# A change to a kernel

A Trainium2 kernel in raw Bass. Each change is traced through the code before it is run; then its result is given, and at the end why.

## The inputs

From the reference program:

~~~python
D_MODEL = 1024
BATCH = 1
SEQ = 512
DEPTH = 2
GRID_W = 64
Q_BLOCK = 128
NORM_EPS = 1e-6
ROPE_THETA = 10000.0
HY_D = 256
HY_ORDER = 2
HY_EMB = 33
HY_BANDS = (HY_EMB - 1) // 2
HY_FILTER_HIDDEN = 64
HY_DECAY_TARGET = 1e-2
HY_FAST_DECAY_PCT = 0.3
HY_SLOW_DECAY_PCT = 1.5
GQA_HEADS = 8
GQA_KV_HEADS = 2
GQA_HEAD_DIM = 64
MLA_HEADS = 4
MLA_Q_RANK = 256
MLA_KV_RANK = 128
MLA_NOPE_DIM = 64
MLA_ROPE_DIM = 32
MLA_V_DIM = 64
D_MIX = HY_D + GQA_HEADS * GQA_HEAD_DIM + MLA_HEADS * MLA_V_DIM
D_FF = 2816
IN_SPLITS = ((HY_ORDER + 1) * HY_D, GQA_HEADS * GQA_HEAD_DIM, GQA_KV_HEADS * GQA_HEAD_DIM,
             GQA_KV_HEADS * GQA_HEAD_DIM, MLA_Q_RANK, MLA_KV_RANK, MLA_ROPE_DIM)
D_IN = 1952
kernel_name = 'hybrid_hyena_gqa_mla_encoder'
F32 = jnp.float32
~~~

The reference program's inputs, by name, type and shape:

~~~text
x: float32 [1, 512, 1024]
mix_pre_norm: float32 [2, 1024]
w_in: float32 [2, 1024, 1952]
hy_conv_w: float32 [2, 3, 768]
hy_conv_b: float32 [2, 768]
hy_filt_w1: float32 [2, 33, 64]
hy_filt_b1: float32 [2, 64]
hy_filt_freq1: float32 [2, 64]
hy_filt_w2: float32 [2, 64, 64]
hy_filt_b2: float32 [2, 64]
hy_filt_freq2: float32 [2, 64]
hy_filt_w3: float32 [2, 64, 1024]
hy_skip: float32 [2, 2, 256]
gqa_q_norm: float32 [2, 64]
gqa_k_norm: float32 [2, 64]
mla_q_a_norm: float32 [2, 256]
mla_w_uq: float32 [2, 256, 384]
mla_kv_a_norm: float32 [2, 128]
mla_w_ukv: float32 [2, 128, 512]
hy_out_norm: float32 [2, 256]
gqa_out_norm: float32 [2, 512]
mla_out_norm: float32 [2, 256]
w_out: float32 [2, 1024, 1024]
mix_post_norm: float32 [2, 1024]
ffn_pre_norm: float32 [2, 1024]
w_up: float32 [2, 1024, 5632]
ffn_conv_w: float32 [2, 3, 5632]
ffn_conv_b: float32 [2, 5632]
w_down: float32 [2, 2816, 1024]
ffn_post_norm: float32 [2, 1024]
~~~

## The kernel

This version passes the check below. Parts that the changes do not touch are left out, as marked.

~~~python
from contextlib import ExitStack
import concourse.bass as bass
import numpy as np
from concourse import mybir
F32 = mybir.dt.float32
F32R = mybir.dt.float32r
ACT = mybir.ActivationFunctionType
ALU = mybir.AluOpType
AX = mybir.AxisListType
P = 128
DM, T, DEPTH = 1024, 512, 2
DC = DM // P
# ... lines 13 to 15 left out
HD, HEMB, HHID = 256, 33, 64
GH, GKV, GD = 8, 2, 64
MH, MQR, MKVR, MN, MR, MV = 4, 256, 128, 64, 32, 64
MD = MN + MR
DFF = 2816
FC = DFF // P
D_IN = 3 * HD + GH * GD + 2 * GKV * GD + MQR + MKVR + MR
NF = T // 2
WIN = -(-D_IN // P)
C_Q = 3 * HD // P
C_K = C_Q + GH * GD // P
C_V = C_K + 1
# ... lines 28 to 39 left out
PM = {}
# ... lines 41 to 52 left out
class Chain:
    def __init__(self, eng, sem):
        self.eng, self.sem, self.n = eng, sem, 0
    def do(self, ins):
        ins.then_inc(self.sem, 1)
        self.n += 1
    def join(self):
        self.eng.wait_ge(self.sem, self.n)
def build(nc, a, out):
    ctx = ExitStack()
    with ctx:
        def sb(name, shape, dt=F32, scope=ctx):
            return scope.enter_context(nc.sbuf_tensor(name, shape, dt))
        def sem(name):
            return ctx.enter_context(nc.semaphore(name))
        xT = sb("xT", [P, DC, T])
        raw = sb("raw", [P, 2, ITEM * P])
        wh = sb("wh", [P, 2, ITEM * P], F32R)
        wl = sb("wl", [P, 2, ITEM * P], F32R)
# ... lines 72 to 78 stand in the diff
        rr = sb("rr", [P, 2, T])
        sq = sb("sq", [P, 2, T])
        acc = sb("acc", [P, T])
        yt = sb("yt", [P, 2, T])
        pad = sb("pad", [P, 2, T + 2])
        cv = sb("cv", [P, 2, T])
        pm = sb("pm", [P, DEPTH * PML])
        h2 = sb("h2", [P, T + 4])
        w3 = sb("w3", [P, DEPTH, 4 * HD])
        eps = sb("eps", [P, 1])
        nm = sb("nm", [P, 2, TC])
        den = sb("den", [P, 2, 2, TC])
# ... lines 91 to 116 left out
        qf = sb("qf", [P, GH // 2, T])
        ka = sb("ka", [P, GKV, T], F32R)
        kb = sb("kb", [P, GKV, T], F32R)
        vg = sb("vg", [P, TC, GKV * GD])
# ... lines 121 to 152 left out
                ukl = sb("ukl", [P, T], F32R, s2)
            yh = sb("yh", [P, DC, T], F32R, s)
            yl = sb("yl", [P, DC, T], F32R, s)
            mkf = sb("mkf", [P, MH, T], F32, s)
            mv = sb("mv", [P, TC, MH * MV], F32, s)
            probT1 = sb("probT1", [P, TC, T], F32, s)
            qpe = sb("qpe", [P, T], F32, s)
            krs = sb("krs", [P, T], F32, s)
        probT = [probT0[:], probT1[:], uc[:, 2:6, :]]
        ysave = probT0
        groot = [rbc[:], cv[:, 1, :], rbc[:]]
        ps = ctx.enter_context(nc.psum_tensor("ps", [P, 8, T], F32))
# ... lines 165 to 171 stand in the diff
                "ysq", "ysq_used", "ycopy", "stat_post", "rms_post", "t_ready",
                "evac", "conv1", "conv_done", "nsq", "nstat", "nstd", "nrm", "nperm", "roped", "vtr", "vcopy", "khi", "klo",
                "fc_mm", "fc_done", "fd_mm", "fd_copy", "fd_done",
                "ha_mm", "hu_copy", "he_mm", "ho_mm", "he_copy", "h_prod", "hc_mm", "h_done",
                "q2hi", "q2lo", "s_tile", "nmax", "p_ready", "pt_tile", "pt_act", "pt_dve", "pv", "den_inv", "inv_wide",
                "inv_tile", "inv_copy", "y_pair", "q_roped",
                "mhi", "mlo", "b7_full", "b7_free",
                "gsq", "gsq_used", "gstat", "gstd", "y_norm", "ygh", "ygl",
                "f_evac", "f_conv1", "f_conv", "f_gelu", "f_prod", "f_hi", "f_lo",
                "o_tr", "o_copy", "dve_self", "act_self"):
            S[name] = sem(name)
        dve_self = S["dve_self"]
        block = ctx.enter_context(nc.Block())
        def one(w, lay):
            return w[bass.ds(lay, 1)]
        SQ_BANKS = [(2, 6), (0, 1)]
        STAT_BANK = [0, 2]
# ... lines 189 to 194 stand in the diff
        B7_SECOND = {1: 2, 3: 4, 5: 5, 6: 6, 7: 8}
        B7_FIRST[7] = 7
        B7_STAT = 5
        HEADS = GH + MH
        PAIRS = HEADS // 2
        SCALE = MD ** -0.5
        @block.sync
        def _(sp):
            tok = a["x"].rearrange("b (c p) d -> p (b c) d", p=P)
            sp.dma_start(ident[:], a["c_ident"]).then_inc(S["ident_in"], 16)
            w_in = a["w_in"].rearrange("l (c p) n -> l p c n", p=P)
            w_out = a["w_out"].rearrange("l (c p) n -> l p c n", p=P)
            w_up = a["w_up"].rearrange("l (c p) n -> l p c n", p=P)
            w_down = a["w_down"].rearrange("l (c p) n -> l p c n", p=P)
            def item(lay, n, src, tiles=ITEM, cols=P):
                slot = item.slot
                item.slot = 1 - slot
                sp.wait_ge(S["lo_ready"], lay * ITEMS + n + 1)
# ... lines 213 to 218 stand in the diff
            x_quarter(0)
            sp.dma_start(zT[:], a["c_z"]).then_inc(S["fconst_in"], 16)
            sp.dma_start(fw1[:], a["hy_filt_w1"].rearrange("l k n -> k l n")).then_inc(S["fconst_in"], 16)
            for i, n in enumerate(("hy_filt_b1", "hy_filt_freq1", "hy_filt_b2", "hy_filt_freq2")):
                sp.dma_start(fst[i:i + 1, :], a[n].rearrange("(o l) n -> o (l n)", o=1)).then_inc(S["fconst_in"], 16)
            x_quarter(1)
            x_quarter(2)
            item(0, 0, w_in[0:1, :, :, 0:P])
            x_quarter(3)
            sp.wait_ge(S["const_ok"], 1)
            for l in range(DEPTH):
                at = slice(l * HHID, (l + 1) * HHID)
                sp.dma_start(fw2[at, at], a["hy_filt_w2"][l]).then_inc(S["fw2_in"], 16)
            stage = pstage[:].rearrange("p (l t) n -> p t l n", t=3)
            g0 = PM["g_out"]
            rows = [(PM["mix_pre"], 0, a["mix_pre_norm"]), (PM["hy_w"], 0, a["hy_conv_w"].rearrange("l k n -> l (k n)")),
# ... lines 235 to 239 left out
                    (0, 1, a["ffn_conv_w"][:, 0, :]), (2 * FC, 1, a["ffn_conv_w"][:, 1, :]),
                    (0, 2, a["ffn_conv_w"][:, 2, :]), (2 * FC, 2, a["ffn_conv_b"])]
            for row, tile, v in rows:
                sp.dma_start(stage[row:row + v.shape[1] // P, tile, :, :],
                             v.rearrange("l (k p) -> k l p", p=P)).then_inc(S["par_in"], 16)
            for n, m in (("gqa_q_norm", "gq"), ("gqa_k_norm", "gk")):
                for half in range(2):
                    sp.dma_start(stage[PM[m]:PM[m] + 1, 0, :, half * GD:(half + 1) * GD],
                                 a[n].rearrange("(o l) n -> o l n", o=1)).then_inc(S["par_in"], 16)
            item(0, 1, w_in[0:1, :, :, P:2 * P])
            for l in range(DEPTH):
# ... lines 251 to 257 stand in the diff
            for lay in range(DEPTH):
                sp.wait_ge(S["x_new"], lay * 2 * DC + DC)
                sp.dma_start(win[:], a["c_win"]).then_inc(S["filt_in"], 16)
                for i in range(2, 4):
                    item(lay, i, w_in[bass.ds(lay, 1), :, :, i * P:(i + 1) * P])
                sp.dma_start(TF[:], a["c_tf"]).then_inc(S["tab_in"], 16)
                sp.dma_start(TI[:], a["c_ti"]).then_inc(S["tab_in"], 16)
# ... lines 265 to 273 stand in the diff
                    sp.dma_start(uqr[:, c, 0:MH * MN].rearrange("p (h n) -> p h n", h=MH), uq[c, :, :, 0:MN]
                                 ).then_inc(S["mla_in"], 16)
                    for half in range(2):
                        at, n0 = MH * (MN + half * MR // 2), MN + half * MR // 2
                        sp.dma_start(uqr[:, c, at:at + MH * MR // 2].rearrange("p (h n) -> p h n", h=MH),
                                     uq[c, :, :, n0:n0 + MR // 2]).then_inc(S["mla_in"], 16)
                uk = a["mla_w_ukv"][lay].rearrange("p (h two n) -> two p h n", h=MH, two=2)
                for two in range(2):
                    sp.dma_start(ukr[:, two * MH * MN:(two + 1) * MH * MN].rearrange("p (h n) -> p h n", h=MH), uk[two]
                                 ).then_inc(S["mla_in"], 16)
                for i in range(2):
                    item(lay, I_OUT + i, w_out[bass.ds(lay, 1), :, :, i * P:(i + 1) * P])
                sp.wait_ge(S["evac"], lay * WIN + WIN)
                for half in range(2):
                    to, src = MN + half * MR // 2, MN + (1 - half) * MR // 2
                    sp.dma_start(krs[to:to + MR // 2, :], kr[src:src + MR // 2, :]).then_inc(S["kr_in"], 16)
                for i in range(2, 4):
                    item(lay, I_OUT + i, w_out[bass.ds(lay, 1), :, :, i * P:(i + 1) * P])
                sp.wait_ge(S["roped"], lay * 6 + 6)
                for hh in range(MH):
                    sp.dma_start(mkf[MN:MD, hh, :], kr[MN:MD, :]).then_inc(S["mk_in"], 16)
                sp.wait_ge(S["q_roped"], lay + 1)
                for hh in range(MH):
                    for half in range(2):
                        to, src = MN + half * MR // 2, (half * MH + hh) * MR // 2
                        sp.dma_start(mqf[to:to + MR // 2, hh, :], qpe[src:src + MR // 2, :]).then_inc(S["mq_in"], 16)
# ... lines 300 to 314 left out
            for c in range(0, DC, 2):
                cols = slice(c * P, (c + 2) * P)
                sp.wait_ge(S["o_copy"], c + 2)
                sp.dma_start(res[:, :, cols], xout[:, :, cols]).then_inc(S["out_sem"], 16)
            sp.wait_ge(S["out_sem"], 16 * (DC // 2))
        @block.gpsimd
        def _(pool):
# ... lines 322 to 334 left out
            def add(lay, b):
                for c in range(1, DC):
                    pool.wait_ge(S["t_ready"], (lay * 2 + b) * DC + c + 1)
                    nc.gpsimd.tensor_tensor(xT[:, c, :], xT[:, c, :], tb[:, c, :], ALU.add).then_inc(S["x_new"], 1)
# ... lines 339 to 342 left out
            for lay in range(DEPTH):
# ... lines 344 to 346 left out
                def q_lo(h):
                    half = h % 2
                    rows, other = slice(half * GD, (half + 1) * GD), slice((1 - half) * GD, (2 - half) * GD)
                    pool.wait_ge(S["q2hi"], lay * GH + h + 1)
                    nc.gpsimd.tensor_tensor(q2[other, half, :], qf[rows, h // 2, :], q2[rows, half, :].bitcast(F32),
# ... lines 352 to 366 left out
                add(lay, 0)
# ... lines 368 to 370 left out
                add(lay, 1)
        @block.scalar
        def _(act):
# ... lines 374 to 380 left out
            def inverse_root(dst, tmp, src, width, bias=True):
                if bias:
                    C.do(A(tmp, src, ACT.Ln, bias=eps[:, 0:1], scale=1.0 / width))
                else:
                    C.do(A(tmp, src, ACT.Ln))
                C.join()
                return A(dst, tmp, ACT.Exp, scale=-0.5 if bias else -1.0)
# ... lines 388 to 411 left out
            def post(lay, b):
                act.wait_ge(S["stat_post"], lay * 2 + b + 1)
                inverse_root(rr[:, 0, :], std[:], ps[:, STAT_BANK[b], :], DM).then_inc(S["rms_post"], 1)
# ... lines 415 to 435 left out
            for lay in range(DEPTH):
# ... lines 437 to 444 left out
                def squares(i, src):
# ... lines 446 to 450 left out
                    A(sq[:, k % 2, :], src, ACT.Square).then_inc(S["nsq"], 1)
                def root(k, width):
                    if k:
                        act.wait_ge(S["nrm"], lay * 7 + k)
                    act.wait_ge(S["nstat"], lay * 7 + k + 1)
                    inverse_root(rr[:, 0, :], std[:], ps[:, ROOT_BANK[k], :], width).then_inc(S["nstd"], 1)
                def khi():
                    act.wait_ge(S["roped"], lay * 6 + 5)
                    for kv in range(GKV):
                        rows = slice(kv * GD, (kv + 1) * GD)
                        for half in range(2):
                            A(ka[half * GD:(half + 1) * GD, kv, :], cv[rows, 0, :], ACT.Copy, scale=GD ** -0.5).then_inc(S["khi"], 1)
                def q_hi(h):
                    rows = slice((h % 2) * GD, (h % 2 + 1) * GD)
                    if h >= 2:
                        act.wait_ge(S["s_tile"], lay * 4 * HEADS + 4 * (h - 1))
                    A(q2[rows, h % 2, :], qf[rows, h // 2, :], ACT.Copy).then_inc(S["q2hi"], 1)
                def filt_copy(k):
# ... lines 469 to 471 left out
                    A(yt[:, 0, :], ps[:, 4 + 2 * (k % 2), :], ACT.Copy).then_inc(S["fd_copy"], 1)
# ... lines 473 to 481 left out
                for t in range(WIN):
# ... lines 483 to 487 left out
                    if 0 <= i < C_Q:
                        conv1(i)
                    if C_Q <= i < C_K:
                        squares(i, qf[:, i - C_Q, :])
                    if i == C_K:
                        squares(i, cv[:, 0, :])
# ... lines 494 to 497 left out
                    if C_Q <= t - 2 <= C_K:
                        root(t - 2 - C_Q, GD)
# ... lines 500 to 510 left out
                    if t == C_K + 4:
# ... lines 512 to 515 left out
                        act.wait_ge(S["mla_in"], (lay + 1) * 16 * 8)
                        for dst, src in ((uqh, uqr), (ukh, ukr)):
                            A(dst[:], src[:], ACT.Copy).then_inc(S["mhi"], 1)
                act.wait_ge(S["h_done"], lay * 2 + 2)
                act.wait_ge(S["nrm"], lay * 7 + 6)
                A(cqh[:], cq[:], ACT.Copy).then_inc(S["mhi"], 1)
                def group_square(k):
                    g = 0 if k < 2 else 1 if k < 6 else 2
                    src, _, _, c0 = GROUPS[g]
                    if k >= 2:
                        act.wait_ge(S["gsq_used"], lay * DC + k - 1)
                    A(sq[:, k % 2, :], src[:, k - c0, :], ACT.Square).then_inc(S["gsq"], 1)
                def group_root(g):
# ... lines 529 to 531 left out
                    inverse_root(groot[g], cv[:, 0, :], ps[:, 7, :], GROUPS[g][2] * P).then_inc(S["gstd"], 1)
                    act.wait_ge(S["gstd"], lay * 3 + g + 1)
                def group_hi(g):
                    src, _, n, c0 = GROUPS[g]
                    for c in range(n):
                        act.wait_ge(S["y_norm"], lay * DC + c0 + c + 1)
                        A(yh[:, c0 + c, :], src[:, c, :], ACT.Copy).then_inc(S["ygh"], 1)
# ... lines 539 to 551 left out
                def inv_wide(p):
# ... lines 553 to 555 left out
                    A(std[:].rearrange("p (c h d) -> p h c d", c=TC, h=2), inv[:].unsqueeze(3).to_broadcast([P, 2, TC, GD]),
                      ACT.Copy).then_inc(S["inv_wide"], 1)
                def inv_copy(p):
# ... lines 559 to 561 left out
                    A(rr[:, p % 2, :], ps[:, 4, :], ACT.Copy).then_inc(S["inv_copy"], 1)
# ... lines 563 to 566 left out
                for h in range(HEADS):
# ... lines 568 to 584 left out
                    if h == 1:
                        act.wait_ge(S["nrm"], lay * 7 + 7)
# ... lines 587 to 626 left out
                for j in range(FC):
                    r = lay * FC + j
                    def tap(k):
                        act.wait_ge(S["f_evac"], r * 2 + k + 1)
                        A(cv[:, k, :], pad[:, k, 1:T + 1], ACT.Identity,
# ... lines 632 to 638 left out
                    A(gact[:], cv[:, 0, :], ACT.Gelu_apprx_tanh).then_inc(S["f_gelu"], 1)
# ... lines 640 to 660 left out
        def _(pe):
            mm = nc.tensor.matmul
            def filt_layer(k):
                w, x = (fw1[:].rearrange("k l n -> k (l n)"), zT[:]) if k == 0 else (fw2[:], h1[:])
                mm(ps[:, 6, :], w, x, start=True, stop=True).then_inc(S["f_mm"], 1)
# ... lines 666 to 690 left out
            def x_stat(q):
                pe.wait_ge(S["xsq_used"], q * DC + DC)
                mm(ps[:, SQ_BANKS[q % 2][0], :], ones[:], acc[:], start=True, stop=True).then_inc(S["xstat"], 1)
            def stat_post(lay, b):
                pe.wait_ge(S["ysq_used"], (lay * 2 + b + 1) * (DC - 1))
                pe.wait_ge(S["ycopy"], (lay * 2 + b) * 4 + 4)
                bank = STAT_BANK[b]
                mm(ps[:, bank, :], ones[:], acc[:], start=True, stop=False)
                pe.wait_ge(S["ysq"], (lay * 2 + b + 1) * DC)
                mm(ps[:, bank, :], ones[:], sq[:, (DC - 1) % 2, :], start=False, stop=True).then_inc(S["stat_post"], 1)
            def tiles(lay, n, slot, bank, tile_n, rh, rl, k0, start, stop, cols=P, gate=None, ks=None):
# ... lines 702 to 704 left out
                for k in ks or range(tile_n):
# ... lines 706 to 710 left out
                    mm(ps[0:cols, bank, :], w_hi, x_hi, start=start and k == 0, stop=False)
                    mm(ps[0:cols, bank, :], w_hi, x_lo, start=False, stop=False)
                    ins = mm(ps[0:cols, bank, :], w_lo, x_hi, start=False, stop=stop and k == tile_n - 1)
                if ks is None or ks[-1] == tile_n - 1:
                    ins.then_inc(S["pe_item"], 1)
            def first_pair(lay, q, n, banks):
                def triple(k, slot):
                    at = slice(k * P, (k + 1) * P)
                    mm(ps[:, banks[slot], :], wh[:, slot, at], gh[:, k, :], start=(k == 0), stop=False)
                    mm(ps[:, banks[slot], :], wh[:, slot, at], gl[:, k, :], start=False, stop=False)
                    ins = mm(ps[:, banks[slot], :], wl[:, slot, at], gh[:, k, :], start=False, stop=(k == DC - 1))
# ... lines 722 to 733 left out
            for lay in range(DEPTH):
# ... lines 735 to 742 left out
                def filt_taps(j):
                    par_, c = divmod(j, 2)
                    if j == 0:
                        pe.wait_ge(S["filt_in"], lay * 16 + 16)
# ... lines 747 to 752 left out
                    for d in range(2):
                        lo = t0 + 1 - d
                        ins = mm(ps[:, b + d, :].rearrange("p (o n) -> p o n", o=2), h2[:, lo:lo + 2 * P - 1:2], w[:, d, :, :],
                                 start=True, stop=True)
                    ins.then_inc(S["fc_mm"], 1)
                def filt_spec(k):
                    b = 4 + 2 * (k % 2)
                    if k == 0:
                        pe.wait_ge(S["tab_in"], lay * 32 + 32)
# ... lines 762 to 764 left out
                    src = hsum if k < 2 else hdif
                    for par_ in range(2):
                        for c in range(2):
                            ins = mm(ps[:, b + par_, :], TF[:, par_, c, k * P:(k + 1) * P], src[:, 2 * par_ + c, :],
                                     start=(c == 0), stop=(c == 1))
                        ins.then_inc(S["fd_mm"], 1)
                def h_turn(o):
# ... lines 772 to 776 left out
                    for j in range(4):
                        par_, c = divmod(j, 2)
                        for cc in range(2):
                            t0 = 2 * P * c + par_
                            at = (j % 2) * HD + cc * P
                            ins = nc.tensor.transpose(ps[:, 4 + j // 2, at:at + P], uc[:, cc, t0:t0 + 2 * P - 1:2], ident[:])
                    ins.then_inc(S["ha_mm"], 1)
                def h_forward(o):
                    pe.wait_ge(S["hu_copy"], lay * 2 + o + 1)
                    for par_ in range(2):
                        for k in range(4):
                            b = (6 if par_ == 0 else 4) + k // 2
                            for c in range(2):
                                ins = mm(ps[:, b, (k % 2) * HD:(k % 2 + 1) * HD], TF[:, par_, c, k * P:(k + 1) * P],
                                         ut[:, 2 * par_ + c, :], start=(c == 0), stop=(c == 1))
                        ins.then_inc(S["he_mm" if par_ == 0 else "ho_mm"], 1)
                def h_inverse(o):
                    pe.wait_ge(S["h_prod"], lay * 2 + o + 1)
                    for cc in range(2):
                        for par_ in range(2):
                            spec = fa if par_ == 0 else fb
                            for k in range(4):
                                ri, fc = divmod(k, 2)
                                lo = fc * HD + cc * P
                                ins = mm(ps[:, 6 + cc, par_ * NF:(par_ + 1) * NF], spec[:, ri, lo:lo + P],
                                         TI[:, par_, k, :], start=(k == 0), stop=(k == 3))
# ... lines 803 to 819 stand in the diff
                        if h == 0:
                            if qc == 0:
                                pe.wait_ge(S["evac"], lay * WIN + WIN - 2)
                            if qc == 2:
                                pe.wait_ge(S["nstd"], lay * 7 + 6)
                            if qc == 3:
                                pe.wait_ge(S["vcopy"], lay + 1)
                        else:
                            pe.wait_ge(S["p_ready"], (lay * HEADS + h - 1) * 4 + qc + 1)
                        if h < GH:
                            if qc == 0:
                                pe.wait_ge(S["q2hi"], lay * GH + h + 1)
# ... lines 832 to 835 left out
                            mm(ps[:, qc, :], q2[:, h % 2, cols], ka[:, h // 4, :], start=True, stop=False)
                            mm(ps[:, qc, :], q2[:, h % 2, cols], kb[:, h // 4, :], start=False, stop=True) \
                                .then_inc(S["s_tile"], 1)
                        else:
                            if h == GH and qc == 0:
                                pe.wait_ge(S["b7_free"], lay * len(B7) + B7_STAT)
                                pe.wait_ge(S["mk_in"], (lay + 1) * 16 * MH)
                                pe.wait_ge(S["mq_in"], (lay + 1) * 16 * 2 * MH)
                            mm(ps[:, qc, :], mqf[0:MD, h - GH, cols], mkf[0:MD, h - GH, :], start=True, stop=True) \
                                .then_inc(S["s_tile"], 1)
                first_pair(lay, lay * 2, 0, (0, 1))
                for t in range(2, WIN):
# ... lines 848 to 862 left out
                    if t == WIN - 1:
                        scores(0)
                    item(t)
                    if t == 2:
                        filt_taps(1)
                    if t == 3:
                        filt_taps(2)
                        filt_taps(3)
                    if t == 4:
                        filt_spec(0)
                        filt_spec(1)
                    if t == 10:
# ... lines 875 to 884 stand in the diff
                        for s_ in range(TC):
                            ins = nc.tensor.transpose(ps[:, 3, s_ * P:(s_ + 1) * P], cv[:, 1, s_ * P:(s_ + 1) * P], ident[:])
                        ins.then_inc(S["vtr"], 1)
                    if t == C_MQ + 2:
                        stat(5, [1, 0], ones, 5)
                pe.wait_ge(S["h_done"], lay * 2 + 2)
                stat(6, [1], ones, 7)
                def group(g):
                    n = GROUPS[g][2]
                    if g == 0:
                        pe.wait_ge(S["b7_free"], lay * len(B7) + B7_STAT)
                    else:
# ... lines 897 to 900 left out
                    mm(ps[:, 7, :], ones[:], acc[:], start=True, stop=True).then_inc(S["gstat"], 1)
                def bank7(k):
# ... lines 903 to 914 left out
                    if kind in ("n", "pe"):
                        at = i * P if kind == "n" else MH * MN
                        n, last = 0, 5
                        for c in range(2):
                            for w, x in ((uqh, cqh), (uqh, cql), (uql, cqh)):
                                ins = mm(ps[:, 7, :], w[:, c, at:at + P], x[:, c, :], start=(n == 0), stop=(n == last))
                                n += 1
                    elif kind == "k":
                        for n, (w, x) in enumerate(((ukh, ckh), (ukh, ckl), (ukl, ckh))):
                            ins = mm(ps[:, 7, :], w[:, i * P:(i + 1) * P], x[:], start=(n == 0), stop=(n == 2))
                    else:
                        cols = slice(i * P, (i + 1) * P)
                        for n, (w, x) in enumerate(((ckh, ukh), (ckh, ukl), (ckl, ukh))):
                            ins = mm(ps[:, 7, 0:MH * MV], w[:, cols], x[:, MH * MN:], start=(n == 0), stop=(n == 2))
# ... lines 929 to 943 left out
                def inverses(p):
                    pe.wait_ge(S["inv_wide"], lay * PAIRS + p + 1)
                    for qc in range(TC):
                        at = slice(qc * P, (qc + 1) * P)
                        ins = nc.tensor.transpose(ps[:, 4, at], std[:, at], ident[:])
                    ins.then_inc(S["inv_tile"], 1)
                def values(p):
# ... lines 951 to 956 left out
                    for sc in range(TC):
                        for half in range(2):
                            h = 2 * p + half
                            v = vg[:, sc, (h // 4) * GD:(h // 4 + 1) * GD] if h < GH else mv[:, sc, (h - GH) * MV:(h - GH + 1) * MV]
                            ins = mm(ps[half * GD:(half + 1) * GD, 6, :], v, probT[h % 3][:, sc, :], start=(sc == 0),
# ... lines 962 to 1032 left out
        def _(dve):
            V = Chain(dve, dve_self)
            tt, ts, stt = nc.vector.tensor_tensor, nc.vector.tensor_scalar, nc.vector.scalar_tensor_tensor
            copy = nc.vector.tensor_copy
            def operand_lo(q, off, c):
                dve.wait_ge(S["gh_ready"], q * DC + c + 1)
                stt(out=gl[:, c, :], in0=xT[:, c, :], scalar=pm[:, bass.ds(off + c, 1)], in1=gh[:, c, :].bitcast(F32),
                    op0=ALU.mult, op1=ALU.subtract).then_inc(S["gl_ready"], 1)
            def ysum(lay, b, m):
                dve.wait_ge(S["ysq"], (lay * 2 + b) * DC + m + 1)
                if m == 0:
                    copy(acc[:], sq[:, 0, :]).then_inc(S["ysq_used"], 1)
                else:
                    dve.wait_ge(S["ysq_used"], (lay * 2 + b) * (DC - 1) + m)
                    tt(acc[:], acc[:], sq[:, m % 2, :], ALU.add).then_inc(S["ysq_used"], 1)
            def xsum(q):
                for c in range(DC):
                    dve.wait_ge(S["xsq"], q * DC + c + 1)
                    x2 = ps[:, SQ_BANKS[q % 2][c % 2], :]
                    if c == 0:
                        copy(acc[:], x2).then_inc(S["xsq_used"], 1)
                    else:
                        dve.wait_ge(S["xsq_used"], q * DC + c)
                        tt(acc[:], acc[:], x2, ALU.add).then_inc(S["xsq_used"], 1)
            def step(lay, b, gain, c):
                y = ysave[:, c, :] if c < 4 else ps[:, c, :]
                stt(out=tb[:, c, :], in0=y, scalar=pm[:, bass.ds(lay * PML + (gain + c), 1)], in1=rr[:, 0, :],
                    op0=ALU.mult, op1=ALU.mult).then_inc(S["t_ready"], 1)
                if c == 0:
                    dve.wait_ge(S["t_ready"], (lay * 2 + b) * DC + 1)
                    tt(xT[:, 0, :], xT[:, 0, :], tb[:, 0, :], ALU.add).then_inc(S["x_new"], 1)
            def sine_arg(k):
                dve.wait_ge(S["f_mm"], k + 1)
                x, n = arg[:, 0, :], arg[:, 1, :]
                V.do(ts(x, ps[:, 6, :], fbf[:, 2 * k:2 * k + 1], fbf[:, 2 * k + 1:2 * k + 2], ALU.add, ALU.mult))
                V.join()
                V.do(ts(n, x, 1.0 / (2 * np.pi), MAGIC, ALU.mult, ALU.add))
                V.join()
                V.do(ts(n, n, -MAGIC, None, ALU.add))
                V.join()
                for part in PI2:
                    V.do(stt(out=x, in0=n, scalar=-part, in1=x, op0=ALU.mult, op1=ALU.add))
# ... lines 1075 to 1077 left out
            V.do(copy(fbf[:], ps[:, 5, 0:4]))
# ... lines 1079 to 1085 left out
            for lay in range(DEPTH):
                col = lay * PML
                def par(name, i=0, rows=slice(0, P)):
                    return pm[rows, bass.ds(col + (PM[name] + i), 1)]
                def evac(t, dst, rows=P):
                    dve.wait_ge(S["pe_item"], lay * ITEMS + t + 3)
                    if 2 <= t < C_Q:
                        dve.wait_ge(S["conv_done"], lay * 6 + t - 1)
                    if t == C_MKR:
                        stt(out=dst, in0=ps[0:rows, W_BANK[t], :], scalar=SCALE, in1=rbc[0:rows, :], op0=ALU.mult,
                            op1=ALU.mult).then_inc(S["evac"], 1)
                    else:
                        tt(dst, ps[0:rows, W_BANK[t], :], rbc[0:rows, :], ALU.mult).then_inc(S["evac"], 1)
                def conv(i):
                    dve.wait_ge(S["conv1"], lay * 6 + i + 1)
                    u = uc[:, i, :]
                    V.do(stt(out=u, in0=pad[:, i % 2, 0:T], scalar=par("hy_w", i), in1=u, op0=ALU.mult, op1=ALU.add))
                    V.join()
                    stt(out=u, in0=pad[:, i % 2, 2:T + 2], scalar=par("hy_w", 12 + i), in1=u, op0=ALU.mult,
                        op1=ALU.add).then_inc(S["conv_done"], 1)
                def taps(j):
# ... lines 1107 to 1110 left out
                    for d in range(2):
                        w = win[:, d, j, :].unsqueeze(1).to_broadcast([P, 2, HD])
                        V.do(tt(yt[:, d, :].rearrange("p (o n) -> p o n", o=2),
                                ps[:, b + d, :].rearrange("p (o n) -> p o n", o=2), w, ALU.mult))
                    V.join()
                    V.do(tt(hsum[:, j, :], yt[:, 0, :], yt[:, 1, :], ALU.add))
                    tt(hdif[:, j, :], yt[:, 0, :], yt[:, 1, :], ALU.subtract).then_inc(S["fc_done"], 1)
                    V.join()
                def spectrum(k):
# ... lines 1120 to 1123 left out
                    e_ = yt[:, 0, :].rearrange("p (o n) -> p o n", o=2)
                    V.do(tt(KP[:, ri, :, fc * HD:(fc + 1) * HD], e_, o_, ALU.add))
                    tt(KM[:, ri, :, fc * HD:(fc + 1) * HD], e_, o_, ALU.subtract).then_inc(S["fd_done"], 1)
                def times(x, kk, o, dst):
                    kre = kk[:, 0:1, o, :].to_broadcast([P, 2, T])
                    kim = kk[:, 1:2, o, :].to_broadcast([P, 2, T])
                    V.do(tt(p1[:], x[:], kre, ALU.mult))
                    V.do(tt(p2[:], x[:], kim, ALU.mult))
                    V.join()
                    V.do(tt(dst[:, 0, :], p1[:, 0, :], p2[:, 1, :], ALU.subtract))
                    V.do(tt(dst[:, 1, :], p1[:, 1, :], p2[:, 0, :], ALU.add))
                    V.join()
                def h_first(o):
                    dve.wait_ge(S["he_copy"], lay * 2 + o + 1)
                    dve.wait_ge(S["ho_mm"], lay * 2 + o + 1)
                    V.do(tt(fa[:], ebuf[:], ps[:, 4:6, :], ALU.add))
                    V.do(tt(fb[:], ebuf[:], ps[:, 4:6, :], ALU.subtract))
                    V.join()
                    times(fa, KP, o, ya)
                def h_second(o):
                    times(fb, KM, o, ebuf)
                    V.do(tt(fa[:], ya[:], ebuf[:], ALU.add))
                    tt(fb[:], ya[:], ebuf[:], ALU.subtract).then_inc(S["h_prod"], 1)
                    V.join()
                def h_gate(o):
                    dve.wait_ge(S["hc_mm"], lay * 2 + o + 1)
                    dve.wait_ge(S["conv_done"], lay * 6 + 4 + 2 * o)
                    for cc in range(2):
                        u = uc[:, cc, :].rearrange("p (n two) -> p two n", two=2)
                        y = ps[:, 6 + cc, :].rearrange("p (two n) -> p two n", two=2)
                        V.do(stt(out=u, in0=u, scalar=par("skip", 2 * o + cc), in1=y, op0=ALU.mult, op1=ALU.add))
                    V.join()
                    V.do(tt(uc[:, 0, :], uc[:, 0, :], uc[:, 2 + 2 * o, :], ALU.mult))
                    V.join()
                    tt(uc[:, 1, :], uc[:, 1, :], uc[:, 3 + 2 * o, :], ALU.mult).then_inc(S["h_done"], 1)
                    dve.wait_ge(S["h_done"], lay * 2 + o + 1)
                def norm(k, parts):
                    dve.wait_ge(S["nstd"], lay * 7 + k + 1)
                    for n, (x, g) in enumerate(parts):
                        ins = stt(out=x, in0=x, scalar=g, in1=rr[:, 0, :], op0=ALU.mult, op1=ALU.mult)
                        if n == len(parts) - 1:
                            ins.then_inc(S["nrm"], 1)
                        else:
# ... lines 1167 to 1179 stand in the diff
                        for half in range(2):
                            dve.wait_ge(S["khi"], lay * 4 + 2 * kv + 2)
                            stt(out=kb[half * GD:(half + 1) * GD, kv, :], in0=cv[rows, 0, :], scalar=GD ** -0.5,
                                in1=ka[rows, kv, :].bitcast(F32), op0=ALU.mult, op1=ALU.subtract).then_inc(S["klo"], 1)
                def mla_lo(k):
                    dst, src, hi_ = ((uql, uqr, uqh), (ukl, ukr, ukh), (cql, cq, cqh), (ckl, ckv, ckh))[k]
                    dve.wait_ge(S["mhi"], lay * 4 + k + 1)
                    tt(dst[:], src[:], hi_[:].bitcast(F32), ALU.subtract).then_inc(S["mlo"], 1)
                def maxima(h):
# ... lines 1189 to 1195 stand in the diff
                xsum(lay * 2)
                taps(0)
                dve.wait_ge(S["rbc_ready"], lay * 2 + 1)
                for t in range(WIN):
                    if t == 5:
                        spectrum(2)
                        spectrum(3)
                    if t == 10:
                        h_gate(0)
                    if t == 11:
                        h_first(1)
                    if t == 14:
# ... lines 1208 to 1214 left out
                    elif t < C_Q:
                        evac(t, pad[:, t % 2, 1:T + 1])
                    elif t < C_K:
                        evac(t, qf[:, t - C_Q, :])
                    elif t == C_K:
                        evac(t, cv[:, 0, :])
                    elif t == C_V:
                        evac(t, cv[:, 1, :])
# ... lines 1223 to 1230 left out
                        taps(1)
                    if t == 3:
                        taps(2)
                        taps(3)
                    if 0 <= t - 1 < C_Q:
                        conv(t - 1)
                    if t == 7:
                        h_second(0)
                    if t == 11:
                        h_second(1)
                    if C_Q <= t - 2 < C_K:
                        norm(t - 2 - C_Q, [(qf[:, t - 2 - C_Q, :], par("gq"))])
# ... lines 1243 to 1251 stand in the diff
                    if t == 4:
                        spectrum(0)
                        spectrum(1)
                    if t == 6:
                        h_first(0)
                mla_lo(0)
                mla_lo(2)
                def group_sum(k):
                    g = 0 if k < 2 else 1 if k < 6 else 2
                    dve.wait_ge(S["gsq"], lay * DC + k + 1)
                    if k == GROUPS[g][3]:
                        if g:
                            dve.wait_ge(S["gstat"], lay * 3 + g)
                        copy(acc[:], sq[:, k % 2, :]).then_inc(S["gsq_used"], 1)
                    else:
                        dve.wait_ge(S["gsq_used"], lay * DC + k)
                        tt(acc[:], acc[:], sq[:, k % 2, :], ALU.add).then_inc(S["gsq_used"], 1)
                def group_norm(g):
                    src, _, n, c0 = GROUPS[g]
                    dve.wait_ge(S["gstd"], lay * 3 + g + 1)
                    for c in range(n):
                        stt(out=src[:, c, :], in0=src[:, c, :], scalar=par("g_out", c0 + c), in1=groot[g], op0=ALU.mult,
                            op1=ALU.mult).then_inc(S["y_norm"], 1)
                def group_lo(g):
                    src, _, n, c0 = GROUPS[g]
                    for c in range(n):
                        dve.wait_ge(S["ygh"], lay * DC + c0 + c + 1)
                        tt(yl[:, c0 + c, :], src[:, c, :], yh[:, c0 + c, :].bitcast(F32), ALU.subtract).then_inc(S["ygl"], 1)
# ... lines 1280 to 1284 left out
                def rotate_kr():
                    rows = slice(MN, MD)
                    dve.wait_ge(S["kr_in"], (lay + 1) * 32)
                    V.do(tt(yt[rows, 0, :], kr[rows, :], rope[rows, 2, :], ALU.mult))
                    V.do(tt(yt[rows, 1, :], krs[rows, :], rope[rows, 4, :], ALU.mult))
                    V.join()
                    tt(kr[rows, :], yt[rows, 0, :], yt[rows, 1, :], ALU.add).then_inc(S["roped"], 1)
                    V.join()
                def bank7(k):
                    kind, i = B7[k]
                    dve.wait_ge(S["b7_full"], lay * len(B7) + k + 1)
                    low, high = slice(0, MN), slice(MN, 2 * MN)
                    if kind == "n":
                        V.do(copy(mqf[0:MN, 2 * i, :], ps[low, 7, :]))
                        copy(mqf[0:MN, 2 * i + 1, :], ps[high, 7, :]).then_inc(S["b7_free"], 1)
                    elif kind == "pe":
                        V.do(tt(yt[:, 0, :], ps[:, 7, :], rope[:, 2, :], ALU.mult))
                        V.do(tt(yt[low, 1, :], ps[high, 7, :], rope[high, 3, :], ALU.mult))
                        V.do(tt(yt[high, 1, :], ps[low, 7, :], rope[low, 3, :], ALU.mult))
                        V.join()
                        nc.vector.sem_inc(S["b7_free"], 1)
                        tt(qpe[:], yt[:, 0, :], yt[:, 1, :], ALU.add).then_inc(S["q_roped"], 1)
                        V.join()
                    elif kind == "k":
                        V.do(ts(mkf[0:MN, 2 * i, :], ps[low, 7, :], SCALE, None, ALU.mult))
                        ts(mkf[0:MN, 2 * i + 1, :], ps[high, 7, :], SCALE, None, ALU.mult).then_inc(S["b7_free"], 1)
# ... lines 1311 to 1317 left out
                def pair_out(p):
                    dst = qf[:, p, :] if p < GH // 2 else cq[:, p - GH // 2, :]
# ... lines 1320 to 1323 left out
                    tt(dst, ps[:, 6, :], rr[:, p % 2, :], ALU.mult).then_inc(S["y_pair"], 1)
# ... lines 1325 to 1379 left out
                def f_low(j):
                    dve.wait_ge(S["f_hi"], lay * FC + j + 1)
                    tt(fl[:, j:j + 1, :], fprod[:].rearrange("p (o t) -> p o t", o=1),
                       fh[:, j:j + 1, :].bitcast(F32), ALU.subtract).then_inc(S["f_lo"], 1)
                for j in range(FC):
                    r = lay * FC + j
                    def f_evac(k):
                        dve.wait_ge(S["pe_item"], lay * ITEMS + j * 2 + (I_UP + k + 3))
                        tt(pad[:, k, 1:T + 1], ps[:, 2 + 2 * (j % 2) + k, :], rbc[:], ALU.mult).then_inc(S["f_evac"], 1)
                    def f_conv(k):
                        dve.wait_ge(S["f_conv1"], r * 2 + k + 1)
                        c = cv[:, k, :]
                        V.do(stt(out=c, in0=pad[:, k, 0:T], scalar=pm[:, bass.ds(col + j + (PM["ffn_w0"] + k * FC), 1)],
                                 in1=c, op0=ALU.mult, op1=ALU.add))
                        V.join()
                        stt(out=c, in0=pad[:, k, 2:T + 2], scalar=pm[:, bass.ds(col + j + (PM["ffn_w2"] + k * FC), 1)],
                            in1=c, op0=ALU.mult, op1=ALU.add).then_inc(S["f_conv"], 1)
# ... lines 1397 to 1404 left out
                    tt(fprod[:], gact[:], cv[:, 1, :], ALU.mult).then_inc(S["f_prod"], 1)
                f_low(FC - 1)
                for m in range(DC - 1):
                    ysum(lay, 1, m)
                dve.wait_ge(S["rms_post"], lay * 2 + 2)
                for c in range(DC + 2):
                    if c < DC:
                        step(lay, 1, PM["ffn_post"], c)
                    if c >= 2 and lay < DEPTH - 1:
                        operand_lo(lay * 2 + 2, col + PML + PM["mix_pre"], c - 2)
                V.join()
def constants():
# ... lines 1417 to 1429 stand in the diff
        inv = (np.float32(10000.0) ** (-np.arange(n, dtype=np.float32) / np.float32(n))).astype(np.float32)
        ang = np.concatenate([rows[:, None].astype(np.float32) * inv, cols[:, None].astype(np.float32) * inv], -1)
        return ang.astype(np.float64)
    rope = np.zeros((P, 5, T), np.float32)
# ... lines 1434 to 1440 stand in the diff
        rope[i * r:(i + 1) * r, 3] = np.sin(m).T if i < MH else -np.sin(m).T
    rope[MN:MN + r, 4] = -np.sin(m).T
    rope[MN + r:MD, 4] = np.sin(m).T
    c["c_rope"] = rope
    bands = (HEMB - 1) // 2
    t = np.linspace(0.0, 1.0, T, dtype=np.float32)[:, None]
    w = (np.float32(2.0 * np.pi) * np.arange(T, dtype=np.float32)[:, None] / np.float32(T)).astype(np.float32)
    f = np.linspace(1e-4, bands - 1, bands, dtype=np.float32)[None, :]
    fw = (f * w).astype(np.float32).astype(np.float64)
    c["c_z"] = np.ascontiguousarray(np.concatenate([t, np.cos(fw), -np.sin(fw)], -1).astype(np.float32).T)
    lo, hi = np.log(1e-2) / 1.5, np.log(1e-2) / 0.3
    deltas = np.linspace(lo, hi, HD, dtype=np.float32)
    window = np.exp((-t * np.abs(deltas)[None, :]).astype(np.float64)).astype(np.float32)
    late = np.concatenate([np.zeros((1, HD), np.float32), window[:-1]])
    tiles = lambda x: x.reshape(2, P, 2, HD).transpose(1, 2, 0, 3).reshape(P, 4, HD)
    c["c_win"] = np.ascontiguousarray(np.stack([tiles(window), tiles(late)], 1))
    theta = np.pi * (2 * np.arange(NF) + 1) / (2 * T)
    tf = np.zeros((P, 2, 2, T), np.float32)
    ti = np.zeros((P, 2, 4, NF), np.float32)
    for par in range(2):
        ang = np.outer(2 * np.arange(NF) + par, theta)
        fwd = np.concatenate([np.cos(ang), -np.sin(ang)], 1)
        for k in range(2):
            tf[:, par, k] = fwd[k * P:(k + 1) * P]
        inv = np.stack([np.cos(ang).T, -np.sin(ang).T]) / T
# ... lines 1466 to 1472 left out
def kernel(**inputs):
# ... lines 1474 to 1476 left out
    arrays = {n: np.ascontiguousarray(inputs[n]) for n in NAMES}
# ... lines 1478 to 1483 left out
~~~

## The check

Each version is built for the chip and then run in the instruction-level simulator with its race detector on. The run must end, and the outputs must be finite and agree with the reference within bounds. A version can fail by a data race, a semaphore race, a deadlock, NaN or inf, wrong values, a read of memory that it has not written, or a refusal by the build. The simulator fills memory that was never written with NaN and refuses most reads of bytes that still belong to an earlier tile.

## Change 1, to the kernel above

~~~diff
--- before.py
+++ after.py
@@ -72,7 +72,6 @@
         ident = sb("ident", [P, P])
         ones = sb("ones", [P, P])
         b64 = sb("b64", [P, P])
-        perm_g = sb("perm_g", [P, P])
         rope = sb("rope", [P, 5, T])
         rbc = sb("rbc", [P, T])
         std = sb("std", [P, T])
@@ -165,7 +164,7 @@
         S = {}
         for name in (
                 "ident_in", "fconst_in", "fw2_in", "const_in", "x_in0", "x_in1", "x_in2", "x_in3", "par_in", "w3_in",
-                "filt_in", "tab_in", "mla_in", "raw0", "raw1", "kr_in", "mk_in", "mq_in", "out_sem",
+                "filt_in", "tab_in", "mla_in", "raw0", "raw1", "sw_in0", "sw_in1", "kr_in", "mk_in", "mq_in", "out_sem",
                 "raw_ok", "const_ok", "x_tr", "x_first", "fst_tr", "par_tr", "par_ok", "f_mm", "f_arg", "f_sin",
                 "hi_ready", "lo_ready", "pe_item",
                 "x_new", "gh_ready", "gl_ready", "xsq", "xsq_used", "xstat", "rbc_ready",
@@ -189,6 +188,7 @@
         LAG = 4
         W_BANK = [0, 1, 3] + [(t - 3) % 2 for t in range(3, WIN - 2)] + [4, 5]
         ROOT_BANK = [2] * 6 + [6]
+        SWAP = [rr[:, 1, :], acc[:]]
         GROUPS = [(uc, 0, 2, 0), (qf, 0, 4, 2), (cq, 0, 2, 6)]
         B7 = [("n", 0), ("n", 1), ("pe", 0), ("k", 0), ("k", 1)] + [("v", i) for i in range(TC)]
         B7_FIRST = {0: 0, 1: 1, 3: 3}
@@ -213,6 +213,16 @@
                 dst = raw[:, slot, :].rearrange("p (c n) -> p c n", n=P)[:, 0:tiles, 0:cols]
                 sp.dma_start(dst, src.rearrange("o p c n -> (o p) c n")).then_inc(S[f"raw{slot}"], 16)
             item.slot = 0
+            def swap_halves(lay, k):
+                x = qf[:, k, :] if k < C_K - C_Q else cv[:, 0, :]
+                sp.wait_ge(S["nrm"], lay * 7 + k + 1)
+                if k >= 2:
+                    sp.wait_ge(S["roped"], lay * 6 + k - 1)
+                half = GD // 2
+                for b in range(P // half):
+                    o = b + 1 - 2 * (b % 2)
+                    sp.dma_start(SWAP[k % 2][b * half:(b + 1) * half, :], x[o * half:(o + 1) * half, :]
+                                 ).then_inc(S[f"sw_in{k % 2}"], 16)
             def x_quarter(i):
                 cols = slice(i * DM // 4, (i + 1) * DM // 4)
                 sp.dma_start(xio[:, :, cols], tok[:, :, cols]).then_inc(S[f"x_in{i}"], 16)
@@ -251,7 +261,7 @@
                 for lo in range(0, 4 * HD, T):
                     sp.dma_start(w3[l * HHID:(l + 1) * HHID, l, lo:lo + T], a["hy_filt_w3"][l][:, lo:lo + T]
                                  ).then_inc(S["w3_in"], 16)
-            for dst, src in ((b64, "c_b64"), (perm_g, "c_perm_g"), (rope, "c_rope")):
+            for dst, src in ((b64, "c_b64"), (rope, "c_rope")):
                 sp.dma_start(dst[:], a[src]).then_inc(S["const_in"], 16)
             sp.wait_ge(S["par_ok"], 3 * DEPTH)
             sp.wait_ge(S["f_sin"], 2)
@@ -265,9 +275,13 @@
                 for i in range(4, WIN - 3, 2):
                     for j in range(2):
                         item(lay, i + j, w_in[bass.ds(lay, 1), :, :, bass.ds((i + j) * P, P)])
+                        if i + j >= C_Q + 4:
+                            swap_halves(lay, i + j - C_Q - 4)
                 for i in range(WIN - 2, WIN):
                     w = min(P, D_IN - i * P)
                     item(lay, i, w_in[bass.ds(lay, 1), :, :, i * P:i * P + w], cols=w)
+                    if i == C_K + 4:
+                        swap_halves(lay, 4)
                 sp.wait_ge(S["h_prod"], lay * 2 + 2)
                 uq = a["mla_w_uq"][lay].rearrange("(c p) (h n) -> c p h n", p=P, h=MH)
                 for c in range(2):
@@ -803,17 +817,12 @@
                     ins.then_inc(S["hc_mm"], 1)
                 def stat(k, chunks, weights, first_sq):
                     pe.wait_ge(S["nsq"], lay * 8 + first_sq + len(chunks))
-                    pe.wait_ge(S["const_in"], 16 * 3)
+                    pe.wait_ge(S["const_in"], 16 * 2)
                     if k:
                         pe.wait_ge(S["nstd"], lay * 7 + k)
                     for n, s_ in enumerate(chunks):
                         ins = mm(ps[:, ROOT_BANK[k], :], weights[:], sq[:, s_, :], start=(n == 0), stop=(n == len(chunks) - 1))
                     ins.then_inc(S["nstat"], 1)
-                def permute(k, src):
-                    pe.wait_ge(S["nrm"], lay * 7 + k + 1)
-                    if k:
-                        pe.wait_ge(S["roped"], lay * 6 + k)
-                    mm(ps[:, 3, :], perm_g[:], src, start=True, stop=True).then_inc(S["nperm"], 1)
                 def scores(h):
                     for qc in range(TC):
                         cols = slice(qc * P, (qc + 1) * P)
@@ -875,10 +884,6 @@
                         h_turn(1)
                     if C_Q <= t - 1 <= C_K:
                         stat(t - 1 - C_Q, [(t - 1 - C_Q) % 2], b64, t - 1 - C_Q)
-                    if C_Q <= t - 3 < C_K:
-                        permute(t - 3 - C_Q, qf[:, t - 3 - C_Q, :])
-                    if t - 3 == C_K:
-                        permute(4, cv[:, 0, :])
                     if t == C_V + 3:
                         pe.wait_ge(S["evac"], lay * WIN + C_V + 1)
                         pe.wait_ge(S["roped"], lay * 6 + 5)
@@ -1167,13 +1172,15 @@
                             V.do(ins)
                             V.join()
                     dve.wait_ge(S["nrm"], lay * 7 + k + 1)
-                def rotate(k, x, rows, table, bank=3):
-                    dve.wait_ge(S["nperm"], lay * 5 + k + 1)
-                    dve.wait_ge(S["const_in"], 16 * 3)
-                    V.do(tt(yt[rows, 0, :], x, rope[rows, table, :], ALU.mult))
-                    V.do(tt(yt[rows, 1, :], ps[rows, bank, :], rope[rows, table + 1, :], ALU.mult))
+                def rotate(k, x):
+                    dve.wait_ge(S[f"sw_in{k % 2}"], (lay * (3 - k % 2) + k // 2 + 1) * 64)
+                    dve.wait_ge(S["const_in"], 16 * 2)
+                    if k:
+                        dve.wait_ge(S["roped"], lay * 6 + k)
+                    V.do(tt(yt[:, 0, :], x, rope[:, 0, :], ALU.mult))
+                    V.do(tt(yt[:, 1, :], SWAP[k % 2], rope[:, 1, :], ALU.mult))
                     V.join()
-                    tt(x, yt[rows, 0, :], yt[rows, 1, :], ALU.add).then_inc(S["roped"], 1)
+                    tt(x, yt[:, 0, :], yt[:, 1, :], ALU.add).then_inc(S["roped"], 1)
                 def klo():
                     for kv in range(GKV):
                         rows = slice(kv * GD, (kv + 1) * GD)
@@ -1189,7 +1196,6 @@
                     for qc in range(TC):
                         dve.wait_ge(S["s_tile"], (lay * HEADS + h) * 4 + qc + 1)
                         nc.vector.reduce_max(nm[:, h % 2, qc:qc + 1], ps[:, qc, :], AX.X, negate=True).then_inc(S["nmax"], 1)
-                everything = slice(0, P)
                 if lay == 0:
                     for c in range(DC):
                         operand_lo(0, PM["mix_pre"], c)
@@ -1243,9 +1249,9 @@
                     if t - 2 == C_K:
                         norm(4, [(cv[:, 0, :], par("gk"))])
                     if C_Q <= t - 3 < C_K:
-                        rotate(t - 3 - C_Q, qf[:, t - 3 - C_Q, :], everything, 0)
+                        rotate(t - 3 - C_Q, qf[:, t - 3 - C_Q, :])
                     if t - 3 == C_K:
-                        rotate(4, cv[:, 0, :], everything, 0)
+                        rotate(4, cv[:, 0, :])
                     if t == C_V + 3:
                         dve.wait_ge(S["vtr"], lay + 1)
                         copy(vg[:], ps[:, 3, :].rearrange("p (s n) -> p s n", s=TC)).then_inc(S["vcopy"], 1)
@@ -1417,13 +1423,6 @@
     c = {}
     c["c_ident"] = np.eye(P, dtype=np.float32)
     c["c_b64"] = np.kron(np.eye(2), np.ones((GD, GD))).astype(np.float32)
-    def swap(n, at, total):
-        m = np.zeros((total, total), np.float32)
-        for i in range(n):
-            m[at + n + i, at + i] = -1.0
-            m[at + i, at + n + i] = 1.0
-        return m
-    c["c_perm_g"] = swap(GD // 2, 0, P) + swap(GD // 2, GD, P)
     rows, cols = np.divmod(np.arange(T), GRID_W)
     def angles(rot):
         n = rot // 4
@@ -1434,7 +1433,7 @@
     g, m = angles(GD), angles(MR)
     for i in range(4):
         rope[i * GD // 2:(i + 1) * GD // 2, 0] = np.cos(g).T
-        rope[i * GD // 2:(i + 1) * GD // 2, 1] = np.sin(g).T
+        rope[i * GD // 2:(i + 1) * GD // 2, 1] = np.sin(g).T if i % 2 else -np.sin(g).T
     r = MR // 2
     for i in range(P // r):
         rope[i * r:(i + 1) * r, 2] = np.cos(m).T
~~~

### Trace

1. The diff, in order.
 - The SBUF tensor `perm_g` goes.
 - Semaphores `sw_in0` and `sw_in1` are added; `nperm` stays in the list.
 - `SWAP = [rr[:, 1, :], acc[:]]` names two existing buffers.
 - New SP helper `swap_halves(lay, k)`: four DMAs from `qf[:, k, :]` or `cv[:, 0, :]` into `SWAP[k % 2]`.
 - The `const_in` loads drop from three to two.
 - SP calls the helper after w_in items 10 to 14.
 - PE: `stat` waits `16 * 2`; `permute` and its calls go, so PSUM bank 3 loses that writer.
 - DVE: `rotate` reads `SWAP` in place of `ps[rows, 3, :]`; `everything` goes.
 - Constants: `c_perm_g` goes; `rope` plane 1 gains a sign.

2. Constants used: 3*HD/P gives C_Q = 6, C_K = 10, C_V = 11. D_IN = 1952 gives WIN = 16. `half = GD // 2` is 32, so `P // half` is 4 blocks.

3. Does the DMA reproduce the permutation? `o = b + 1 - 2 * (b % 2)` maps 0,1,2,3 to 1,0,3,2, so each 64-row head swaps its 32-row halves. The old matrix had `m[at + n + i, at + i] = -1.0`, which as lhsT gives the first half minus the second half's rows, and the second half plus the first's. The sign moves to the table: `np.sin(g).T if i % 2 else -np.sin(g).T`, negative for blocks 0 and 2. The values agree. Every partition of `SWAP` is written. In the printed lines plane 1 is read only by `rotate`; the MLA code uses planes 2 to 4.

4. Semaphore arithmetic. Each swap raises its semaphore by 4*16 = 64. Even k are 0, 2, 4 (three per layer) and odd k are 1, 3 (two per layer). The wait is `(lay * (3 - k % 2) + k // 2 + 1) * 64`. Layer 0: k=0 gives 64, k=1 64, k=2 128, k=3 128, k=4 192. Layer 1: k=0 gives 256, k=1 192, k=4 384. These are the exact totals. Can a later swap fill an earlier count? The Trainium skill's DMA page warns that in-flight DMAs sharing a semaphore can do this. Swap k+2 waits `S["roped"], lay * 6 + k - 1` in its own numbering, which is rotate k finished, hence its wait already met. Swap 0 of layer 1 waits nrm 8, a later layer. The four DMAs of one swap are waited for as a full 64. No partial count is trusted.

5. Source bytes. `swap_halves` waits `S["nrm"], lay * 7 + k + 1`, raised by the last `stt` of norm k on x. The rotate that overwrites x waits for sw_in first, so the DMA's read has finished. For k = 4, `cv[:, 0, :]` is read by khi only after roped 5.

6. Destination `rr[:, 1, :]`. Printed users of slot 1 are `inv_copy` and `pair_out` for odd p. In layer 0 neither has run yet; in layer 1 the last `pair_out` on DVE lies well before norm 0 on the same engine, whose nrm follows the layer's chain through `rms_post` and `rbc_ready`. Root writes only `rr[:, 0, :]`. After swap 4, rotate 4 reads the slot and raises roped to 5; ACT waits that in `khi` before any attention `inv_copy`. Closed on both sides.

7. Destination `acc`. `xsum` writes it and PE `x_stat` reads it. DVE waits `S["rbc_ready"], lay * 2 + 1` before its t loop, so norm 1 and swap 1 come after that read. Nothing printed touches `acc` during the window: `stat` takes `sq` directly. The next writer, `group_sum(0)`, is on DVE after rotates 1 and 3, whose reads were joined.

8. Reuse of `SWAP` and `yt`. In `rotate` the two multiplies are V.do, then `V.join()`, so reads of `SWAP` have finished before the add that raises roped. Would rotate k overwrite `yt` under the add of rotate k-1? The old order came through permute's roped wait; the new lines `if k: dve.wait_ge(S["roped"], lay * 6 + k)` supply it. For k = 0 the sw_in wait descends from nrm, as the nperm wait did. The Vector page says its drain does not secure a read after write, and the retained join covers exactly that.

9. Could SP block the pipeline? Swap k comes after item k+10 and needs nrm k+1. DVE reaches norm k at t = k+8, after evac k+8, whose weights are already loaded. Its nstd comes from ACT `root` at t = k+8 and PE `stat` at t = k+7. First: swap 0 after item 10, norm 0 at t = 8. Middle: swap 2 after item 12 needs nrm 3 (t = 10) and roped 1, from rotate 0 at t = 9. Last: swap 4 after item 14 needs nrm 5 at t = 12, with item 15 still unissued; rotate 4 follows at t = 13. PE needs item 15 only at t = 15. Rotate k-1 at t = k+8 needs swap k-1, issued before item k+10. Table loads precede the item loop. ACT's operand-rounding waits are among lines left out, so how far it looks ahead is not visible; the printed edges hold no cycle.

10. Removed PE waits. Bank 3 at t = 14 is written by the V transpose, which keeps its evac 12 and roped 5 waits, so item 2's use of the bank is past. `scores` on bank 3 keeps its vcopy wait. `stat` on bank 2 keeps its nstd wait. No reader of nperm remains in the printed code.

11. `const_in`: two DMAs reach 32, and both printed waits are 32. Any use in the omitted lines is not visible. Operand legality: SBUF to SBUF copies of 32 partitions by 512 floats on SP are plain HWDGE copies with partitions in dim 0; the DVE inputs all start at partition 0, so no cross-quadrant pair arises. Space falls by one tensor.

12. Forecast: the riskiest new access is the DMA write into `SWAP[k % 2]` for k >= 2, and the `roped` wait of k - 1 in `swap_halves` closes it. The SP ordering leaves slack, with ACT's unseen lookahead the only residue. The version is expected to pass.

Verdict before the run: it passes the check (chance of passing: 84 in 100).

### Result

The version passed the check. It also gave the right result on a Trainium2 chip.

## Why change 1 passed

A near version failed with a semaphore race:

~~~text
SemaphoreRace: DVE (I-9862) waits for semaphore $115 sw_in >= 64, which can be met by SP (I-121) (incremented it to 16), SP (I-122) (incremented it to 32), SP (I-123) (incremented it to 48), SP (I-124) (incremented it to 64) and also by SP (I-122) (incremented it to 32), SP (I-123) (incremented it to 48), SP (I-124) (incremented it to 64), SP (I-128) (incremented it to 80): on hardware the wait may pass after either.
~~~

From that version to this one:

~~~diff
--- before.py
+++ after.py
@@ -165,5 +165,5 @@
         for name in (
                 "ident_in", "fconst_in", "fw2_in", "const_in", "x_in0", "x_in1", "x_in2", "x_in3", "par_in", "w3_in",
-                "filt_in", "tab_in", "mla_in", "raw0", "raw1", "sw_in", "kr_in", "mk_in", "mq_in", "out_sem",
+                "filt_in", "tab_in", "mla_in", "raw0", "raw1", "sw_in0", "sw_in1", "kr_in", "mk_in", "mq_in", "out_sem",
                 "raw_ok", "const_ok", "x_tr", "x_first", "fst_tr", "par_tr", "par_ok", "f_mm", "f_arg", "f_sin",
                 "hi_ready", "lo_ready", "pe_item",
@@ -223,5 +223,5 @@
                     o = b + 1 - 2 * (b % 2)
                     sp.dma_start(SWAP[k % 2][b * half:(b + 1) * half, :], x[o * half:(o + 1) * half, :]
-                                 ).then_inc(S["sw_in"], 16)
+                                 ).then_inc(S[f"sw_in{k % 2}"], 16)
             def x_quarter(i):
                 cols = slice(i * DM // 4, (i + 1) * DM // 4)
@@ -1174,6 +1174,8 @@
                     dve.wait_ge(S["nrm"], lay * 7 + k + 1)
                 def rotate(k, x):
-                    dve.wait_ge(S["sw_in"], (lay * 5 + k + 1) * 64)
+                    dve.wait_ge(S[f"sw_in{k % 2}"], (lay * (3 - k % 2) + k // 2 + 1) * 64)
                     dve.wait_ge(S["const_in"], 16 * 2)
+                    if k:
+                        dve.wait_ge(S["roped"], lay * 6 + k)
                     V.do(tt(yt[:, 0, :], x, rope[:, 0, :], ALU.mult))
                     V.do(tt(yt[:, 1, :], SWAP[k % 2], rope[:, 1, :], ALU.mult))
~~~

The version holds because `SWAP` has two slots and each slot now has its own semaphore. The easiest break was the DMA count. `swap_halves` gates only `k >= 2` on `roped`, so swaps 0 and 1 wait for no rotate of their own layer and can be in flight together.

In the near version both raised `sw_in`, and a DVE wait, likely that of `rotate(0, ...)`, asked for 64. The message says I-121 to I-124 can meet it, and so can I-122, I-123, I-124 with I-128. I-121 to I-124 are likely swap 0's four DMAs and I-128 one of swap 1's. DVE could then pass with one block of `SWAP[0]` not yet landed.

Now `.then_inc(S[f"sw_in{k % 2}"], 16)` and the matching wait keep even and odd swaps apart. Within one parity, `sp.wait_ge(S["roped"], lay * 6 + k - 1)` holds swap k until rotate k-2 has met its wait; across layers, the wait on `nrm` does so. Each wait, 64 up to 192 in layer 0, is then its semaphore's whole total.

The rule comes from the message; the Trainium skill's DMA page agrees: one semaphore per in-flight slot, not per stream. The added `roped` wait in `rotate` orders reuse of `yt`; a version with the split semaphores but without that wait was not run.

The trace in hindsight. Step 4 decided it: it recounted the per-parity totals (three swaps even, two odd, 64 each), named the hazard of in-flight DMAs sharing a semaphore, and closed it with the `roped` wait of k - 1 and the layer's `nrm`. Step 8 rightly covered the other new line, the `roped` wait before `yt` is reused. Steps 9 and 11 left two doubts on omitted lines, ACT's lookahead and unseen uses of `const_in`; the run ended and passed, so neither caused a failure. Step 6 also leans on where `khi` is called, which is left out.

To carry over. When a double-buffered DMA fill replaces a compute step, check whether the fills of both slots can be in flight at once; if so, a wait for one slot's fill alone needs that slot's own semaphore, and it must count every increment of that semaphore that is ordered neither after the wait nor after the increments it counts.
